# A change to a kernel

A Trainium2 kernel in raw Bass. Each change is traced through the code before it is run; then its result is given, and at the end why.

## The inputs

From the reference program:

~~~python
D_MODEL = 1024
BATCH = 1
SEQ = 256
DEPTH = 4
N_MIXERS = 3
SB_HEADS = 16
SB_HEAD_DIM = D_MODEL // SB_HEADS
SB_BLOCK = 128
SSD_EXPAND = 2
SSD_D_INNER = SSD_EXPAND * D_MODEL
SSD_HEAD_DIM = 64
SSD_HEADS = SSD_D_INNER // SSD_HEAD_DIM
SSD_GROUPS = 8
SSD_HPG = SSD_HEADS // SSD_GROUPS
SSD_STATE = 128
SSD_CONV = 4
SSD_CHUNK = 128
SSD_CONV_DIM = SSD_D_INNER + 2 * SSD_GROUPS * SSD_STATE
SSD_IN_DIM = SSD_D_INNER + SSD_CONV_DIM + SSD_HEADS
SSD_NORM_GROUP = SSD_D_INNER // SSD_GROUPS
SC_WIDTH = 3
D_FF = 2816
RMS_EPS = 1e-6
N_SB_LAYERS = (DEPTH + 2) // 3
N_SSD_LAYERS = (DEPTH + 1) // 3
N_SC_LAYERS = DEPTH // 3
kernel_name = "hybrid_sb_ssd_shortconv_macaron"
_drawn_inputs = setup_inputs
def setup_inputs(seed: int = 0) -> dict:
    key = jax.random.key(seed)
    ks = jax.random.split(key, 24)
    f32 = jnp.float32
    def wn(k, shape, fan_in):
        return jax.random.normal(k, shape, f32) * (fan_in ** -0.5)
    def gain(k, shape):
        return 1.0 + 0.01 * jax.random.normal(k, shape, f32)
    dt0 = jnp.exp(jax.random.uniform(ks[14], (N_SSD_LAYERS, SSD_HEADS), f32)
                  * (np.log(0.1) - np.log(0.001)) + np.log(0.001))
    dt_bias = dt0 + jnp.log(-jnp.expm1(-dt0))
    return {
        "x": jax.random.normal(ks[0], (BATCH, SEQ, D_MODEL), f32),
        "ffn1_norm": gain(ks[1], (DEPTH, D_MODEL)),
        "ffn1_w_gu": wn(ks[2], (DEPTH, D_MODEL, 2 * D_FF), D_MODEL),
        "ffn1_w_down": wn(ks[3], (DEPTH, D_FF, D_MODEL), D_FF),
        "mix_norm": gain(ks[4], (DEPTH, D_MODEL)),
        "ffn2_norm": gain(ks[5], (DEPTH, D_MODEL)),
        "ffn2_w_gu": wn(ks[6], (DEPTH, D_MODEL, 2 * D_FF), D_MODEL),
        "ffn2_w_down": wn(ks[7], (DEPTH, D_FF, D_MODEL), D_FF),
        "sb_w_qkv": wn(ks[8], (N_SB_LAYERS, D_MODEL, 3 * D_MODEL), D_MODEL),
        "sb_w_o": wn(ks[9], (N_SB_LAYERS, D_MODEL, D_MODEL), D_MODEL),
        "ssd_w_in": wn(ks[10], (N_SSD_LAYERS, D_MODEL, SSD_IN_DIM), D_MODEL),
        "ssd_conv_w": wn(ks[11], (N_SSD_LAYERS, SSD_CONV, SSD_CONV_DIM), SSD_CONV),
        "ssd_conv_b": 0.01 * jax.random.normal(ks[12], (N_SSD_LAYERS, SSD_CONV_DIM), f32),
        "ssd_dt_bias": dt_bias,
        "ssd_a_log": jnp.log(jax.random.uniform(ks[15], (N_SSD_LAYERS, SSD_HEADS), f32, 1.0, 16.0)),
        "ssd_d": gain(ks[16], (N_SSD_LAYERS, SSD_HEADS)),
        "ssd_norm": gain(ks[17], (N_SSD_LAYERS, SSD_D_INNER)),
        "ssd_w_out": wn(ks[18], (N_SSD_LAYERS, SSD_D_INNER, D_MODEL), SSD_D_INNER),
        "sc_w_in": wn(ks[19], (N_SC_LAYERS, D_MODEL, 3 * D_MODEL), D_MODEL),
        "sc_conv_w": wn(ks[20], (N_SC_LAYERS, SC_WIDTH, D_MODEL), SC_WIDTH),
        "sc_w_out": wn(ks[21], (N_SC_LAYERS, D_MODEL, D_MODEL), D_MODEL),
        "final_norm": gain(ks[22], (D_MODEL,)),
    }
def setup_inputs(seed=0):
    import zlib
    import numpy as np
    out = dict(_drawn_inputs(seed))
    spreads = {}
    factors = {'ffn1_norm': 5.483,
     'mix_norm': 2.973,
     'ffn2_norm': 7.427,
     'ssd_conv_b': 26.811,
     'ssd_d': 64.0,
     'ssd_norm': 56.256,
     'final_norm': 31.819}
    for name, (base, spread) in spreads.items():
        noise = np.random.default_rng([zlib.crc32(name.encode()), seed]).standard_normal(out[name].shape)
        drawn = base * np.exp(spread * noise) if base else spread * noise
        out[name] = __import__('jax').numpy.asarray(drawn.astype(out[name].dtype))
    for name, factor in factors.items():
        out[name] = (out[name] * factor).astype(out[name].dtype)
    return out
~~~

## The kernel

This version passes the check below. Parts that the changes do not touch are left out, as marked.

~~~python
from contextlib import ExitStack
import concourse.bass as bass
from concourse import mybir
F32 = mybir.dt.float32
F32R = mybir.dt.float32r
ACT = mybir.ActivationFunctionType
ALU = mybir.AluOpType
P = 128
SEQ, D, DFF = 256, 1024, 2816
HALVES = SEQ // P
KD = D // P
NB = D // 512
QUARTERS = NB * HALVES
EPS = 1e-6
HEADS, HEAD_DIM = 16, 64
HEADS_PER_J = 4
SSD_IN, SSD_INNER, SSD_G, SSD_HPG, SSD_P, SSD_N = 6176, 2048, 8, 4, 64, 128
# ... lines 18 to 20 left out
ARENA = 16000
LOG_EXP_SET = 6
BLOCK = 2048
# ... lines 24 to 63 left out
PHASES = [("ffn", 0, 0), ("attention", 0, 0), ("ffn", 0, 1),
# ... lines 65 to 68 left out
def build_trunk(nc, x, ffn1_norm, ffn1_w_gu, ffn1_w_down, mix_norm, ffn2_norm, ffn2_w_gu,
# ... lines 70 to 72 left out
    base, total = [], 0
# ... lines 74 to 78 left out
    def nth(kind, p):
        return sum(1 for k, _, _ in PHASES[:p] if k == kind)
    def before(p, **per_phase):
        return sum(per_phase.get(k, 0) for k, _, _ in PHASES[:p])
    def rows_before(p):
        return before(p, attention=1, ssd=1, conv=1)
    def raw_base(p):
        return before(p, ssd=3 * SSD_G, conv=2 * KD)
    def chan_base(p):
        return before(p, ssd=4 * SSD_G, conv=KD)
    def tap_base(p):
        return before(p, ssd=3 * 4 * SSD_G, conv=SC_W * KD)
    def tap_count(p, g, c, i):
        return tap_base(p) + 12 * g + 6 * (c // 2) + 2 * (i - 1) + c % 2 + 1
# ... lines 93 to 101 stand in the diff
        bounds = (0, 0, 2, 5, 9, 12, 16)
        return list(range(bounds[i], bounds[i + 1]))
    def out_blocks(kind):
        return {"attention": (12, 2), "ssd": (25, 4), "conv": (16, 2)}[kind]
    def rows(w, r0, nr, c0, nc_):
        return w[r0:r0 + nr * P, c0:c0 + nc_].rearrange("(k p) c -> p k c", p=P)
    def mixer_block(kind, index, i):
        if kind == "attention":
# ... lines 110 to 119 left out
        if kind == "ssd":
# ... lines 121 to 132 left out
            kq, n = divmod(i - 25, NB)
# ... lines 134 to 139 left out
        kh, n = divmod(i - 16, NB)
# ... lines 141 to 186 left out
    with ctx:
        ctx.enter_context(nc.allow_non_contiguous_dma(reason="parameter rows"))
        def sb(name, shape, dt=F32):
            return ctx.enter_context(nc.sbuf_tensor(name, shape, dt))
        def sem(name):
            return ctx.enter_context(nc.semaphore(name))
# ... lines 193 to 196 left out
        xt_hi = sb("xt_hi", [P, KD, SEQ], F32R)
        xt_lo = sb("xt_lo", [P, KD, SEQ], F32R)
        mt_hi = sb("mt_hi", [P, 2 * KD, SEQ], F32R)
        mt_lo = sb("mt_lo", [P, 2 * KD, SEQ], F32R)
# ... lines 201 to 215 left out
        rstd_row = sb("rstd_row", [P, SEQ])
        neg_half = sb("neg_half", [P, 2])
        arena = sb("arena", [P, ARENA])
        FFN_SLOTS = STAGE_SLOTS - SSD_STAGE_SLOTS
        TOP = ARENA - FFN_SLOTS * BLOCK
        stage += [arena[:, TOP + BLOCK * i:TOP + BLOCK * (i + 1)] for i in range(FFN_SLOTS)]
        used = [0]
        def area(n, fresh=False):
            if fresh:
                used[0] = 0
            v = arena[:, used[0]:used[0] + n]
            used[0] += n
            assert used[0] <= ARENA, used[0]
            return v
        xg = area(QUARTERS * 512, True).rearrange("p (i c) -> p i c", i=QUARTERS)
        xn = area(HALVES * D).rearrange("p (h c) -> p h c", h=HALVES)
        squares = area(QUARTERS * 512).rearrange("p (i c) -> p i c", i=QUARTERS)
        sg, hid = squares[:, 0:2, :], squares[:, 2:4, :]
        p1 = area(512)
        p5 = area(512)
        p57 = area(512)
        p16 = area(512)
        assert used[0] + 3 * P + D <= TOP
# ... lines 239 to 253 stand in the diff
            "p (c g r l) -> p c g r l", g=SSD_G, c=2, r=SSD_HPG)
        z_sb = area(HALVES * SSD_INNER).rearrange("p (h c) -> p h c", h=HALVES)
        chan = area(4 * SEQ).rearrange("p (c t) -> p c t", c=4)
        xdt = area(2 * 256).rearrange("p (h c) -> p h c", h=2)
        xd = area(2 * 256).rearrange("p (h c) -> p h c", h=2)
        x_end = area(256)
        h_prev = x_end
        b_tok = area(P)
        cb = area(2 * P).rearrange("p (c l) -> p c l", c=2)
        y_sb = area(2 * 256).rearrange("p (h c) -> p h c", h=2)
# ... lines 264 to 285 left out
        yss = sb("yss", [P, 2])
        yms = sb("yms", [P, 4])
        yrstd = sb("yrstd", [P, 2])
        bank = [ctx.enter_context(nc.psum_tensor(f"bank{i}", [P, 512], F32)) for i in range(8)]
# ... lines 290 to 295 stand in the diff
        hi_done = sem("hi_done")
        lo_done = sem("lo_done")
        block_used = sem("block_used")
        x_in = [sem(f"x_in{n}") for n in range(NB)]
# ... lines 300 to 313 left out
        diag_done = sem("diag_done")
        xs_scaled = sem("xs_scaled")
        xs2_hi_done = sem("xs2_hi_done")
        xs2_lo_done = sem("xs2_lo_done")
# ... lines 318 to 323 left out
        xt_lo_done = sem("xt_lo_done")
# ... lines 325 to 338 left out
        mt_ps = sem("mt_ps")
        mt_src = sem("mt_src")
        mt_hi_done = sem("mt_hi_done")
        mt_lo_done = sem("mt_lo_done")
# ... lines 343 to 346 left out
        xd_done = sem("xd_done")
        z_silu = sem("z_silu")
        v_ps, v_done = sem("v_ps"), sem("v_done")
        qk_ps, qk_done = sem("qk_ps"), sem("qk_done")
# ... lines 351 to 356 stand in the diff
        acum_t_done, seg_out = sem("acum_t_done"), sem("seg_out")
        seg_in = [sem(f"seg_in{q}") for q in range(4)]
        zz_ps, zz_done = sem("zz_ps"), sem("zz_done")
        raw_ps, tap_first, tap_done, chan_done = sem("raw_ps"), sem("tap_first"), sem("tap_done"), sem("chan_done")
# ... lines 361 to 371 left out
        def acc_wait(eng, p, i):
            kind = PHASES[p][0]
            if i == 3:
                eng.wait_ge(block_used, base[p + 1])
            elif kind == "ffn":
                eng.wait_ge(acc_ready, before(p, ffn=3, attention=2, ssd=2, conv=2) + i + 1)
            elif i == 1:
                eng.wait_ge(block_used, base[p + 1] - 1)
            else:
                eng.wait_ge(acc_ready, before(p, ffn=3, attention=2, ssd=2, conv=2) + i // 2 + 1)
# ... lines 382 to 398 left out
        CBIAS = YNORM + SSD_INNER // P
        SCTAPS = CBIAS + SSD_CONV_DIM // P
        @block.sync
        def _(sp):
# ... lines 403 to 414 left out
            def load(m):
# ... lines 416 to 421 left out
                dst, done = stage[slot], stage_in[slot]
# ... lines 423 to 460 left out
        def _(pool):
            pool.memset(ident[:, :], 0.0).then_inc(const_zero, 1)
            pool.wait_ge(const_zero, 1)
            pool.affine_select(out=ident[:, :], in_=ident[:, :], compare_op=ALU.not_equal, fill=1.0,
                               base=0, pattern=[[-1, P]], channel_multiplier=1).then_inc(const_done, 1)
# ... lines 466 to 473 left out
            pool.affine_select(out=upper[:, :], in_=upper[:, :], compare_op=ALU.is_ge, fill=0.0,
                               base=0, pattern=[[1, P]], channel_multiplier=-1).then_inc(const_done, 1)
            pool.affine_select(out=neg_lower[:, :], in_=neg_lower[:, :], compare_op=ALU.is_ge, fill=0.0,
                               base=0, pattern=[[-1, P]], channel_multiplier=1).then_inc(const_done, 1)
            pool.affine_select(out=keep[:, :], in_=keep[:, :], compare_op=ALU.is_gt, fill=0.0,
                               base=0, pattern=[[1, P]], channel_multiplier=-1).then_inc(const_done, 1)
            pool.affine_select(out=bar[:, :], in_=bar[:, :], compare_op=ALU.is_gt, fill=-1e30,
                               base=0, pattern=[[1, P]], channel_multiplier=-1).then_inc(const_done, 1)
# ... lines 482 to 484 left out
            def root(mean, t, result, step_sem, first, done, scale):
                pool.tensor_scalar(t[:, 2:4], mean, scale, EPS, ALU.mult, ALU.add).then_inc(step_sem, 1)
                pool.wait_ge(step_sem, first)
                pool.tensor_tensor(result, t[:, 2:4], neg_half[:, :], ALU.pow).then_inc(done, 1)
            def phase_rstd(p):
                pool.wait_ge(sq_done, QUARTERS * (p + 1))
                pool.tensor_tensor(ms[:, 0:2], ss[:, 0:2], ss[:, 2:4], ALU.add).then_inc(rms_step, 1)
                pool.wait_ge(rms_step, 2 * p + 1)
                root(ms[:, 0:2], ms, rstd[:, :], rms_step, 2 * p + 2, rstd_done, 1.0 / D)
# ... lines 494 to 496 left out
                if PHASES[p][0] == "ffn":
                    pool.tensor_scalar(half_rstd[:, :], rstd[:, :], 0.5, None, ALU.mult).then_inc(half_done, 1)
                    return
                if rows_before(p) >= 1:
                    pool.wait_ge(row_ps, rows_before(p))
# ... lines 502 to 507 stand in the diff
                for u in range(N_UNITS):
                    if UNITS[u] != "S":
                        continue
                    b22 = rows(w_gu, 512, 4, unit_col(u), 512)
                    other, to = home[p, u, "B12"][0], home[p, u, "B11"][0]
                    pool.wait_ge(w_summed, 2 * sums_before(nth("ffn", p), u) + SUM_STEP["A1"])
                    pool.dma_start(stage[other][:, :].rearrange("p (k c) -> p k c", k=4), b22,
                                   accum_op=ALU.add).then_inc(a3_in, 16)
                    pool.wait_ge(lo_done, base[p] + FFN_ORDER.index((u, "A1")) + 1)
                    pool.dma_start(stage[to][:, :].rearrange("p (k c) -> p k c", k=4), b22,
                                   accum_op=ALU.add).then_inc(a2_in, 16)
            for p in range(n_phases + 1):
                phase_rstd(p)
                if p < n_phases and PHASES[p][0] == "ffn":
                    weight_sums(p)
                if p < n_phases and PHASES[p][0] == "ssd":
                    def y_root(g):
                        pool.wait_ge(y_act, 2 * (g + 1))
                        root(yss[:, :], yms, yrstd[:, :], y_pool, g + 1, y_rstd, 1.0 / (SSD_INNER // SSD_G))
                    pool.wait_ge(xs2_lo_done, QUARTERS)
                    pool.wait_ge(acum_t_done, 1)
# ... lines 529 to 534 stand in the diff
                    for g in range(SSD_G):
                        if g >= 1:
                            y_root(g - 1)
                        pool.wait_ge(tok_dve, 2 * g + 1)
                        pool.wait_ge(decay_done, SSD_G + g + 1)
                        for c in range(2):
                            d = decay[:, c, g, :, :]
                            pool.tensor_tensor(d, d, cb[:, c:c + 1, :].to_broadcast([P, SSD_HPG, P]),
                                               ALU.mult).then_inc(wdec_done, 1)
                    y_root(SSD_G - 1)
        @block.scalar
        def _(act):
            def split(n):
                if n >= total:
                    return
                s, q, c = slot_of[n], n % SPLIT_SLOTS, block_columns(n)
                p = max(r for r in range(n_phases) if base[r] <= n)
                u, name = FFN_ORDER[n - base[p]] if PHASES[p][0] == "ffn" else (0, None)
                sums = sums_before(nth("ffn", p), u)
                if name in SUM_STEP:
                    act.wait_ge(w_summed, len(SUM_STEP) * sums + SUM_STEP[name])
                elif name == "A2":
                    act.wait_ge(a2_in, 16 * (sums + 1))
                elif name == "A3":
                    act.wait_ge(a3_in, 16 * (sums + 1))
                else:
                    act.wait_ge(stage_in[s], loaded[n])
                if n >= SPLIT_SLOTS:
                    act.wait_ge(block_used, n - SPLIT_SLOTS + 1)
                act.activation(w_hi[q][:, 0:c], stage[s][:, 0:c], ACT.Copy).then_inc(hi_done, 1)
# ... lines 565 to 600 left out
            def ffn(p):
                f, b0 = nth("ffn", p), base[p]
                def silu(u, i, cols, source):
                    if u == 0:
                        act.wait_ge(rstd_done, p + 1)
                    for h in range(HALVES):
# ... lines 607 to 609 left out
                        act.activation(sg[:, h, 0:cols], source(h), ACT.Silu,
                                       scale=rstd[:, h:h + 1]).then_inc(silu_done, 1)
# ... lines 612 to 648 left out
                for i in range(len(FFN_ORDER)):
                    if i == 2 and p == 0:
                        act.wait_ge(par_ps, 2)
                        act.activation(par[:, N_NORM:], tb[0][:, 0:N_TAP + N_REST], ACT.Copy).then_inc(par_sb, 1)
# ... lines 653 to 659 left out
            def attention(p):
# ... lines 661 to 665 left out
                act.add_instruction(mybir.InstLoadActFuncSet(
                    act_func_set_id=LOG_EXP_SET, name=nc.get_next_instruction_name(),
                    engine=mybir.EngineType.Activation))
                for n in range(NB):
                    for h in range(HALVES):
                        if h == 0:
# ... lines 672 to 701 stand in the diff
                        act.activation(sp_hi[:, h % 3, :], softplus[:, h % 2, :], ACT.Copy).then_inc(sp_hi_done, 1)
# ... lines 703 to 725 stand in the diff
                    act.activation(acum[:, :], tb[1][:, 0:CH], ACT.Copy).then_inc(dt_act, 1)
                    act.wait_ge(dt_act, 5)
                    act.activation(e_off[:, :], acum[:, SSD_HEADS:CH], ACT.Exp).then_inc(dt_act, 1)
                    act.wait_ge(dt_dve, 10)
                    act.activation(to_end[:, :], dts[:, 7, 0:SSD_HEADS], ACT.Exp).then_inc(dt_act, 1)
                def z_copy(n, halves=(0, 1)):
                    for h in halves:
                        if h == 0:
                            act.wait_ge(zz_ps, n + 1)
                        else:
                            act.wait_ge(block_used, b0 + 2 * n + 3)
                        act.activation(z_sb[:, h, 512 * n:512 * (n + 1)], up[h][:, :], ACT.Copy,
                                       scale=rstd[:, h:h + 1]).then_inc(zz_done, 1)
                def decay_exp(s):
                    act.wait_ge(seg_done, SSD_HPG * (s + 1))
                    d = decay[:, s // SSD_G, s % SSD_G, :, :]
                    act.activation(d, d, ACT.Exp).then_inc(decay_done, 1)
                z_copy(0, (0,))
                act.wait_ge(dt_dve, 1)
                act.activation(dts[:, 1, :], dts[:, 0, :], ACT.Abs).then_inc(dt_act, 1)
                act.wait_ge(dt_act, 1)
                act.activation(dts[:, 2, :], dts[:, 1, :], ACT.Exp, scale=-1.0).then_inc(dt_act, 1)
                act.wait_ge(dt_act, 2)
                act.activation(dts[:, 3, :], dts[:, 2, :], ACT.Ln, bias=1.0).then_inc(dt_act, 1)
                act.wait_ge(bc_in, 48)
                act.activation(dts[:, 8, 0:SSD_HEADS], a_log_bc[:, :], ACT.Exp).then_inc(dt_act, 1)
# ... lines 752 to 761 left out
                def conv_first(g, c):
# ... lines 763 to 770 left out
                    act.activation(chan[:, c, :], bank[c][:, 0:SEQ], ACT.Identity,
                                   bias=par[:, CBIAS + k:CBIAS + k + 1], scale=par[:, t:t + 1]).then_inc(tap_first, 1)
# ... lines 773 to 790 left out
                def y_hi(g):
                    act.wait_ge(mt_ps, mtp_base(p) + g + 1)
                    for c in range(2):
                        k = YNORM + 2 * g + c
                        last = act.activation(mt_hi[:, 2 * g + c, :], up[0][:, c * SEQ:(c + 1) * SEQ], ACT.Copy,
                                              scale=par[:, k:k + 1])
# ... lines 797 to 854 left out
        def _(dve):
            def split(n):
                if n >= total:
                    return
                s, q, c = slot_of[n], n % SPLIT_SLOTS, block_columns(n)
                dve.wait_ge(hi_done, n + 1)
                dve.tensor_tensor(w_lo[q][:, 0:c], stage[s][:, 0:c], w_hi[q][:, 0:c].bitcast(F32),
                                  ALU.subtract).then_inc(lo_done, 1)
# ... lines 863 to 916 left out
            def ffn(p):
# ... lines 918 to 968 left out
                def released(u, name, i):
# ... lines 970 to 976 left out
                    elif name == "B21":
                        dve.wait_ge(block_used, b0 + i + 1)
# ... lines 979 to 983 left out
                    elif name == "A4":
                        dve.wait_ge(block_used, b0 + i + 1)
# ... lines 986 to 995 left out
                for i in range(len(FFN_ORDER)):
# ... lines 997 to 1002 left out
                    if i + 2 < len(FFN_ORDER):
# ... lines 1004 to 1006 left out
                        elif name == "A3" and not BY_DMA:
                            weight_sum(u, "A2")
                        elif name == "B21":
                            weight_sum(u, "A4")
                    if i == 2 and N_SUMS:
                        x_sums_lo()
            def attention(p):
                a, b0 = nth("attention", p), base[p]
# ... lines 1015 to 1039 stand in the diff
                for j in range(4):
                    split(b0 + 8 + 2 * j)
# ... lines 1042 to 1049 stand in the diff
                        if h >= 2:
# ... lines 1051 to 1057 stand in the diff
                                          ALU.mult).then_inc(sp_masked, 1)
                        dve.wait_ge(sp_hi_done, H + 1)
                        dve.tensor_tensor(sp_lo[:, h % 3, :], softplus[:, h % 2, :], sp_hi[:, h % 3, :].bitcast(F32),
                                          ALU.subtract).then_inc(sp_done, 1)
                        if m == 2 and j < 3:
# ... lines 1063 to 1071 stand in the diff
            def ssd(p):
                b0 = base[p]
                split(b0 + 2)
                row = lambda k: dts[:, k, :]
                both = lambda v: v.unsqueeze(1).to_broadcast([P, 2, SSD_HEADS])
                pair = lambda v: v.rearrange("p (c h) -> p c h", c=2)
                dve.wait_ge(row_done, rows_before(p) + 1)
                for i in range(QUARTERS):
                    h = i % 2
# ... lines 1081 to 1095 stand in the diff
                for h in range(HALVES):
                    cols = slice(SSD_HEADS * h, SSD_HEADS * (h + 1))
                    mm = dve.scalar_tensor_tensor(row(0)[:, cols], bank[1][:, cols], rstd[:, h:h + 1], dt_bias_bc[:, :],
                                                  ALU.mult, ALU.add)
                mm.then_inc(dt_dve, 1)
                dve.wait_ge(dt_act, 3)
                chain(dt_dve, 2, dve.tensor_scalar(row(4), row(2), 1.0, None, ALU.add))
                chain(dt_dve, 3, dve.tensor_scalar(row(5), row(4), 1.0, None, ALU.subtract))
                chain(dt_dve, 4, dve.tensor_tensor(row(1), row(2), row(5), ALU.subtract))
# ... lines 1105 to 1109 left out
                dve.scalar_tensor_tensor(pair(row(0)), pair(row(6)), -1.0, both(dts[:, 8, 0:SSD_HEADS]),
                                         ALU.mult, ALU.mult).then_inc(dt_dve, 1)
# ... lines 1112 to 1114 left out
                dve.tensor_tensor(dta_lo[:, :], row(0), dta_hi[:, :].bitcast(F32), ALU.subtract).then_inc(dta_split, 1)
                def segments(s):
                    c, g = divmod(s, SSD_G)
                    dve.wait_ge(seg_in[2 * c + g // 4], 16)
                    for r in range(SSD_HPG):
                        col = SSD_HEADS * c + SSD_HPG * g + r
                        dve.tensor_scalar(decay[:, c, g, r, :], decay[:, c, g, r, :],
                                          acum[:, col:col + 1], 0.0, ALU.subtract, ALU.min).then_inc(seg_done, 1)
                split(b0 + 4)
# ... lines 1124 to 1129 stand in the diff
                        segments(s)
                    split(b0 + 6 + i)
                def taps(g, c0):
                    for i in range(1, SSD_CONV):
                        for c in (c0, c0 + 1):
# ... lines 1135 to 1139 left out
                            dve.scalar_tensor_tensor(chan[:, c, i:SEQ], bank[c][:, 0:SEQ - i], par[:, t:t + 1],
                                                     chan[:, c, i:SEQ], ALU.mult, ALU.add).then_inc(tap_done, 1)
                def heads(v):
                    return v.rearrange("p (r d) -> p r d", r=SSD_HPG)
                def y_rows(g):
# ... lines 1145 to 1147 left out
                    dve.tensor_tensor(y_sb[:, 0, :], up[0][:, 0:256], xd[:, 0, :], ALU.add).then_inc(y_step, 1)
                    dve.tensor_tensor(heads(y_sb[:, 1, :]), heads(up[1][:, 256:512]),
                                      by_column(e_off[:, h0:h0 + SSD_HPG], SSD_P), ALU.mult).then_inc(y_step, 1)
# ... lines 1151 to 1153 left out
                    dve.tensor_tensor(y_sb[:, :, :], y_sb[:, :, :], z_sb[:, :, 256 * g:256 * (g + 1)],
                                      ALU.mult).then_inc(y_step, 1)
                def y_lo(g):
                    dve.wait_ge(mt_hi_done, mt_base(p) + g + 1)
# ... lines 1158 to 1162 left out
                    last.then_inc(mt_lo_done, 1)
# ... lines 1164 to 1245 left out
        def _(pe):
            PASSES = ((0, 0), (0, 1), (1, 0))
# ... lines 1248 to 1253 left out
            def w_stationary(out_, x_, w, passes, start, stop):
                for a, b in passes:
                    mm = pe.matmul(out_, w[b], x_[a], start=start and (a, b) == (0, 0), stop=stop and (a, b) == (1, 0),
                                   skip_group_check=True)
# ... lines 1258 to 1296 left out
            def ffn(p):
# ... lines 1298 to 1315 left out
                def first_block(n, kh):
                    for passes in parts_of(True):
                        for h in range(HALVES):
# ... lines 1319 to 1322 left out
                            for k in range(4):
                                mm = x_stationary(bank[4 + h][:, :], x_pair(4 * kh + k, h * P, P), w_pair(n, 512 * k, 512),
                                                  passes, start=kh == 0 and k == 0, stop=kh == 1 and k == 3)
# ... lines 1326 to 1412 left out
            def out_part(p, kq, nb, h, ks=range(4)):
                kind = PHASES[p][0]
                first, nk = out_blocks(kind)
                n, i = base[p] + first + NB * kq + nb, 2 * nb + h
# ... lines 1417 to 1423 stand in the diff
                    t = (slice(None), 4 * kq + k, slice(h * P, (h + 1) * P))
                    mm = x_stationary(acc(i)[:, :], (mt_hi[t], mt_lo[t]), w_pair(n, 512 * k, 512), PASSES,
                                      start=kq == 0 and k == 0, stop=kq == nk - 1 and k == 3)
                if ks[-1] < 3:
                    return
                if h == 1:
                    mm.then_inc(block_used, 1)
                elif kq == nk - 1:
                    mm.then_inc(acc_ready, 1)
                if kq == nk - 1:
                    entry_early(p + 1, i)
            def out_projection(p, from_kq=0):
                for kq in range(from_kq, out_blocks(PHASES[p][0])[1]):
# ... lines 1437 to 1446 stand in the diff
                a, b0 = nth("attention", p), base[p]
                for nb in range(NB):
                    for kh in range(2):
                        n = b0 + 2 * nb + kh
                        block_in(n)
                        if nb == 0:
                            pe.wait_ge(xt_hi_done, QUARTERS * p + 2 * kh + 2)
                        else:
                            pe.wait_ge(row_done, rows_before(p) + 1)
                        for passes in parts_of(nb == 0):
                            if passes == PASSES[2:]:
                                pe.wait_ge(xt_lo_done, QUARTERS * p + 2 * kh + 2)
                            for h in range(HALVES):
# ... lines 1460 to 1465 left out
                                if nb == 0 and kh == 0 and h == 0 and PASSES[0] in passes:
                                    entry_last(p)
                        mm.then_inc(block_used, 1)
                        if nb == 0 and kh == 0:
                            rstd_to_row(p)
                def qk_slice(j, s):
                    kh, c = divmod(s, 4)
                    n = b0 + 4 + 2 * j + kh
# ... lines 1474 to 1482 stand in the diff
                    pe.wait_ge(qk_done, 4 * (4 * a + j + 1))
                    if h >= 3:
                        pe.wait_ge(log_att_done, H - 2)
                    elif h == 0:
# ... lines 1487 to 1494 stand in the diff
                              skip_group_check=True).then_inc(z_ps, 1)
                def cumulate(h):
                    H = HEADS * a + h
# ... lines 1498 to 1500 left out
                    z = z_bank[h % 3]
                    for part in (sp_hi, sp_lo):
                        pe.matmul(z[:, 0:SEQ + P], neg_lower_r[:, :], part[:, h % 3, :], start=False, stop=True,
                                  skip_group_check=True)
                    for part in (sp_hi, sp_lo):
                        mm = pe.matmul(z[:, P:SEQ], neg_ones_r[:, :], part[:, h % 3, SEQ:SEQ + P], start=False, stop=True,
                                       skip_group_check=True)
                    mm.then_inc(cum_ps, 1)
# ... lines 1509 to 1532 stand in the diff
                for h in range(HEADS):
                    j, m = divmod(h, HEADS_PER_J)
                    if j < 3:
                        qk_slice(j + 1, 2 * m)
# ... lines 1537 to 1555 left out
            def ssd(p):
# ... lines 1557 to 1560 left out
                def dt_block():
                    block_in(b0 + 1)
                    pe.wait_ge(xt_lo_done, QUARTERS * (p + 1))
# ... lines 1564 to 1567 left out
                    mm.then_inc(block_used, 1)
# ... lines 1569 to 1584 left out
                for nb in range(4):
                    for kh in range(2):
# ... lines 1587 to 1590 left out
                        for passes in parts_of(n == b0):
                            for h in range(HALVES):
# ... lines 1593 to 1598 left out
                                for k in range(4):
                                    mm = x_stationary(up[h][:, :], z_pair(4 * kh + k, h), w_pair(n, 512 * k, 512),
                                                      passes, start=kh == 0 and k == 0, stop=kh == 1 and k == 3)
# ... lines 1602 to 1754 left out
~~~

## The check

Each version is built for the chip and then run in the instruction-level simulator with its race detector on. The run must end, and the outputs must be finite and agree with the reference within bounds. A version can fail by a data race, a semaphore race, a deadlock, NaN or inf, wrong values, a read of memory that it has not written, or a refusal by the build. The simulator fills memory that was never written with NaN and refuses most reads of bytes that still belong to an earlier tile.

## Change 1, to the kernel above

~~~diff
--- before.py
+++ after.py
@@ -93,9 +93,9 @@
     def src_base(p):
         return before(p, conv=KD)
     def mt_base(p):
-        return before(p, attention=4, ssd=SSD_G, conv=KD)
+        return before(p, attention=KD, ssd=SSD_G, conv=KD)
     def mtp_base(p):
-        return before(p, attention=4, ssd=SSD_G)
+        return before(p, attention=KD, ssd=SSD_G)
     def ssd_chunk(g, c):
         return (2 * g, 2 * g + 1, SSD_INNER // P + g, SSD_INNER // P + SSD_G + g)[c]
     def sets_beside(i):
@@ -239,15 +239,13 @@
         x_sum = xn.rearrange("p h (s c) -> p (h s) c", s=2)
         par_rows = area(3 * P).rearrange("p (t c) -> p t c", t=3)
         final_gain = area(D)
-        v_sb = area(HALVES * D, True).rearrange("p (h c) -> p h c", h=HALVES)
+        v_sb = area(HALVES * 2 * D, True).rearrange("p (h c) -> p h c", h=HALVES)
         q_t = area(2 * 2 * SEQ).rearrange("p (b c t) -> p b c t", b=2, c=2)
-        k_t = area(2 * 2 * SEQ).rearrange("p (b c t) -> p b c t", b=2, c=2)
-        z_abs = area(2 * 384).rearrange("p (b c) -> p b c", b=2)
-        z_exp = area(2 * 384).rearrange("p (b c) -> p b c", b=2)
-        z_ln = area(2 * 384).rearrange("p (b c) -> p b c", b=2)
+        k_t = area(2 * 4 * SEQ).rearrange("p (b c e t) -> p b c e t", b=2, c=2, e=2)
+        z_soft = area(2 * 384).rearrange("p (b c) -> p b c", b=2)
         softplus = area(2 * 384).rearrange("p (b c) -> p b c", b=2)
-        log_att = area(2 * 384).rearrange("p (b c) -> p b c", b=2)
         att = area(2 * 384).rearrange("p (b c) -> p b c", b=2)
+        assert used[0] <= TOP
         CH = 2 * SSD_HEADS
         seg_rows = nc.dram_tensor("seg_rows", (CH, P), F32).ap()
         decay = area(SSD_G * 2 * SSD_HPG * P, True).rearrange(
@@ -290,6 +288,8 @@
         up = bank[4:6]
         tb = bank[6:8]
         z_bank = bank[4:7]
+        def o_bank(pair):
+            return bank[3] if pair in (1, 3, 5) else bank[7]
         def acc(i):
             return bank[i]
         stage_in = [sem(f"stage_in{i}") for i in range(STAGE_SLOTS)]
@@ -351,6 +351,7 @@
         z_ps, abs_done, exp_done, ln_done = sem("z_ps"), sem("abs_done"), sem("exp_done"), sem("ln_done")
         sp_step, sp_masked, sp_hi_done, sp_done = sem("sp_step"), sem("sp_masked"), sem("sp_hi_done"), sem("sp_done")
         const_rounded = sem("const_rounded")
+        padded = sem("padded")
         cum_ps, log_att_done, att_done = sem("cum_ps"), sem("log_att_done"), sem("att_done")
         dt_act, dt_dve = sem("dt_act"), sem("dt_dve")
         cum2_ps, seg_done, decay_done = sem("cum2_ps"), sem("seg_done"), sem("decay_done")
@@ -502,6 +503,14 @@
                 for h in range(HALVES):
                     pool.tensor_scalar(rstd_diag[:, h, :], ident[:, :], rstd[:, h:h + 1], None,
                                        ALU.mult).then_inc(diag_done, 1)
+                if PHASES[p][0] == "attention":
+                    pool.wait_ge(xt_lo_done, QUARTERS * (p + 1))
+                    pool.wait_ge(diag_done, 2 * rows_before(p) + 2)
+                    n_pad = 3 * nth("attention", p)
+                    pool.memset(k_t.rearrange("p b c e t -> p (b c e t)"), 0.0).then_inc(padded, 1)
+                    for h in range(HALVES):
+                        pool.wait_ge(padded, n_pad + h + 1)
+                        pool.memset(v_sb[:, h, :].rearrange("p (q s) -> p q s", s=256)[:, :, 64:192], 0.0).then_inc(padded, 1)
             def weight_sums(p):
                 _, layer, index = PHASES[p]
                 w_gu = (ffn1_w_gu, ffn2_w_gu)[index][layer]
@@ -529,6 +538,8 @@
                     pool.dma_start(seg_rows, acum_t[:, :]).then_inc(seg_out, 16)
                     pool.wait_ge(seg_out, 16)
                     for q in range(4):
+                        if q >= 1:
+                            pool.wait_ge(block_used, base[p] + 4 + q)
                         rows_ = seg_rows[16 * q:16 * (q + 1), :].rearrange("(a h) l -> a (h l)", a=1)
                         pool.dma_start(decay[:, q // 2, 4 * (q % 2):4 * (q % 2 + 1), :, :].rearrange("p g r l -> p (g r l)"),
                                        rows_.to_broadcast([P, 16 * P])).then_inc(seg_in[q], 16)
@@ -672,30 +683,31 @@
                             act.wait_ge(v_ps, NB * a + n + 1)
                         else:
                             act.wait_ge(block_used, b0 + 2 * n + 2)
-                        act.activation(v_sb[:, h, 512 * n:512 * (n + 1)], bank[4 + 2 * n + h][:, :],
+                        act.activation(v_sb[:, h, D * n:D * (n + 1)].rearrange("p (q s c) -> p q s c", q=4, s=4)[:, :, 0:4:3, :],
+                                       bank[4 + 2 * n + h][:, :].rearrange("p (q e c) -> p q e c", q=4, e=2),
                                        ACT.Copy, scale=rstd[:, h:h + 1]).then_inc(v_done, 1)
                     split(b0 + 4 + 2 * n)
                     split(b0 + 5 + 2 * n)
                 def attend(h):
                     act.wait_ge(log_att_done, HEADS * a + h + 1)
-                    act.activation(att[:, h % 2, :], log_att[:, h % 2, :], ACT.Exp).then_inc(att_done, 1)
-                def o_hi(j):
-                    act.wait_ge(mt_ps, mtp_base(p) + j + 1)
-                    act.activation(mt_hi[:, 2 * j:2 * j + 2, :], tb[1][:, :].rearrange("p (j t) -> p j t", j=2),
+                    act.activation(att[:, h % 2, :], att[:, h % 2, :], ACT.Exp).then_inc(att_done, 1)
+                def o_hi(pair):
+                    act.wait_ge(mt_ps, mtp_base(p) + pair + 1)
+                    act.activation(mt_hi[:, pair, :], o_bank(pair)[:, 0:SEQ],
                                    ACT.Copy).then_inc(mt_hi_done, 1)
                 for j in range(4):
                     split(b0 + 8 + 2 * j)
                     for m in range(HEADS_PER_J):
                         h = HEADS_PER_J * j + m
                         H = HEADS * a + h
-                        if j >= 1 and m == 3:
-                            o_hi(j - 1)
+                        if h >= 5 and h % 2:
+                            o_hi((h - 5) // 2)
                         act.wait_ge(z_ps, H + 1)
-                        act.activation(z_abs[:, h % 2, :], z_bank[h % 3][:, 0:384], ACT.Abs).then_inc(abs_done, 1)
+                        act.activation(z_soft[:, h % 2, :], z_bank[h % 3][:, 0:384], ACT.Abs).then_inc(abs_done, 1)
                         act.wait_ge(abs_done, H + 1)
-                        act.activation(z_exp[:, h % 2, :], z_abs[:, h % 2, :], ACT.Exp, scale=-1.0).then_inc(exp_done, 1)
+                        act.activation(z_soft[:, h % 2, :], z_soft[:, h % 2, :], ACT.Exp, scale=-1.0).then_inc(exp_done, 1)
                         act.wait_ge(exp_done, H + 1)
-                        act.activation(z_ln[:, h % 2, :], z_exp[:, h % 2, :], ACT.Ln, bias=1.0).then_inc(ln_done, 1)
+                        act.activation(z_soft[:, h % 2, :], z_soft[:, h % 2, :], ACT.Ln, bias=1.0).then_inc(ln_done, 1)
                         if h >= 2:
                             attend(h - 2)
                         act.wait_ge(sp_masked, H + 1)
@@ -703,23 +715,24 @@
                         if m == (1 if j < 3 else 3):
                             split(b0 + 9 + 2 * j)
                 attend(HEADS - 2)
+                o_hi(6)
+                split(b0 + 16)
                 attend(HEADS - 1)
-                o_hi(3)
-                for i in (16, 17):
-                    split(b0 + i)
+                o_hi(7)
+                split(b0 + 17)
             def ssd(p):
                 b0 = base[p]
                 split(b0 + 2)
                 rstd_row_copy(p)
+                split(b0 + 3)
+                act.add_instruction(mybir.InstLoadActFuncSet(
+                    act_func_set_id=LOG_EXP_SET, name=nc.get_next_instruction_name(),
+                    engine=mybir.EngineType.Activation))
                 for i in range(QUARTERS):
                     h, n = i % 2, i // 2
                     act.wait_ge(xs_scaled, i + 1)
                     act.activation(xt_hi[:, 4 * n:4 * (n + 1), h * P:(h + 1) * P],
                                    xg[:, i, :].rearrange("p (k t) -> p k t", k=4), ACT.Copy).then_inc(xs2_hi_done, 1)
-                split(b0 + 3)
-                act.add_instruction(mybir.InstLoadActFuncSet(
-                    act_func_set_id=LOG_EXP_SET, name=nc.get_next_instruction_name(),
-                    engine=mybir.EngineType.Activation))
                 def small_vectors():
                     act.wait_ge(cum2_ps, 1)
                     act.activation(acum_t[:, :], tb[0][0:CH, 0:P], ACT.Copy).then_inc(acum_t_done, 1)
@@ -1015,25 +1028,33 @@
                 for i in range(2, 8):
                     split(b0 + i)
                 def qk_scale(j, c):
-                    if c < 3:
-                        dve.wait_ge(qk_ps, 3 * (4 * a + j) + c + 1)
+                    if c < 2:
+                        dve.wait_ge(qk_ps, 3 * (4 * a + j) + 2)
                     else:
                         dve.wait_ge(block_used, b0 + 4 + 2 * j + 2)
-                    dst = (q_t if c < 2 else k_t)[:, j % 2, c % 2, :]
-                    dve.scalar_tensor_tensor(dst, bank[c][:, 0:SEQ], HEAD_DIM ** -0.5 if c < 2 else 1.0,
-                                             rstd_row[:, :], ALU.mult, ALU.mult).then_inc(qk_done, 1)
+                    qk = bank[c // 2][:, SEQ * (c % 2):SEQ * (c % 2 + 1)]
+                    if c < 2:
+                        dve.scalar_tensor_tensor(q_t[:, j % 2, c, :], qk, HEAD_DIM ** -0.5,
+                                                 rstd_row[:, :], ALU.mult, ALU.mult).then_inc(qk_done, 1)
+                        return
+                    if j == 0:
+                        dve.wait_ge(padded, 3 * a + 1)
+                    for e in range(2):
+                        r = slice(HEAD_DIM * e, HEAD_DIM * (e + 1))
+                        mm = dve.tensor_tensor(k_t[r, j % 2, c % 2, e, :], qk[r, :], rstd_row[r, :], ALU.mult)
+                    mm.then_inc(qk_done, 1)
                 def weigh(h):
                     dve.wait_ge(cum_ps, HEADS * a + h + 1)
-                    e = log_att[:, h % 2, :].rearrange("p (b c) -> p b c", b=3)
+                    e = att[:, h % 2, :].rearrange("p (b c) -> p b c", b=3)
                     z = z_bank[h % 3][:, 0:384].rearrange("p (b c) -> p b c", b=3)
                     dve.scalar_tensor_tensor(e[:, 0:3:2, :], z[:, 0:3:2, :], 0.0,
                                              bar[:, :].unsqueeze(1).to_broadcast([P, 2, P]), ALU.min, ALU.add)\
                        .then_inc(sp_step, 1)
                     dve.tensor_scalar(e[:, 1, :], z[:, 1, :], 0.0, None, ALU.min).then_inc(log_att_done, 1)
-                def o_lo(j):
-                    dve.wait_ge(mt_hi_done, mt_base(p) + j + 1)
-                    dve.tensor_tensor(mt_lo[:, 2 * j:2 * j + 2, :], tb[1][:, :].rearrange("p (j t) -> p j t", j=2),
-                                      mt_hi[:, 2 * j:2 * j + 2, :].bitcast(F32), ALU.subtract).then_inc(mt_lo_done, 1)
+                def o_lo(pair):
+                    dve.wait_ge(mt_hi_done, mt_base(p) + pair + 1)
+                    dve.tensor_tensor(mt_lo[:, pair, :], o_bank(pair)[:, 0:SEQ],
+                                      mt_hi[:, pair, :].bitcast(F32), ALU.subtract).then_inc(mt_lo_done, 1)
                 dve.wait_ge(row_done, rows_before(p) + 1)
                 for c in range(4):
                     qk_scale(0, c)
@@ -1042,8 +1063,8 @@
                     for m in range(HEADS_PER_J):
                         h = HEADS_PER_J * j + m
                         H = HEADS * a + h
-                        if j >= 1 and m == 3:
-                            o_lo(j - 1)
+                        if h >= 5 and h % 2:
+                            o_lo((h - 5) // 2)
                         if j < 3 and m >= 2:
                             qk_scale(j + 1, 2 * m - 4)
                             qk_scale(j + 1, 2 * m - 3)
@@ -1051,7 +1072,7 @@
                             weigh(h - 2)
                         dve.wait_ge(ln_done, H + 1)
                         dve.scalar_tensor_tensor(softplus[:, h % 2, :], z_bank[h % 3][:, 0:384], 0.0,
-                                                 z_ln[:, h % 2, :], ALU.max, ALU.add).then_inc(sp_step, 1)
+                                                 z_soft[:, h % 2, :], ALU.max, ALU.add).then_inc(sp_step, 1)
                         dve.wait_ge(sp_step, HEADS * 2 * a + h + 1 + max(0, h - 1))
                         diag = softplus[:, h % 2, :].rearrange("p (b c) -> p b c", b=3)[:, 0:3:2, :]
                         dve.tensor_tensor(diag, diag, keep[:, :].unsqueeze(1).to_broadcast([P, 2, P]),
@@ -1063,9 +1084,10 @@
                             split(b0 + 9 + 2 * j)
                 weigh(HEADS - 2)
                 split(b0 + 15)
+                o_lo(6)
                 weigh(HEADS - 1)
-                o_lo(3)
                 split(b0 + 16)
+                o_lo(7)
             def chain(semaphore, value, instruction):
                 instruction.then_inc(semaphore, 1)
                 dve.wait_ge(semaphore, value)
@@ -1081,15 +1103,9 @@
                     x4 = xg[:, i, :].rearrange("p (k t) -> p k t", k=4)
                     dve.tensor_tensor(x4, x4, rstd_row[:, h * P:(h + 1) * P].unsqueeze(1).to_broadcast([P, 4, P]),
                                       ALU.mult).then_inc(xs_scaled, 1)
-                for i in range(QUARTERS):
-                    h, n = i % 2, i // 2
-                    t = (slice(None), slice(4 * n, 4 * (n + 1)), slice(h * P, (h + 1) * P))
-                    dve.wait_ge(xs2_hi_done, i + 1)
-                    dve.tensor_tensor(xt_lo[t], xg[:, i, :].rearrange("p (k t) -> p k t", k=4),
-                                      xt_hi[t].bitcast(F32), ALU.subtract).then_inc(xs2_lo_done, 1)
-                split(b0 + 3)
                 dve.wait_ge(block_used, b0 + 2)
                 dve.tensor_copy(dt_chan, bank[0][0:SSD_HEADS, 0:SEQ]).then_inc(dt_copied, 1)
+                split(b0 + 3)
                 dve.wait_ge(rstd_done, p + 1)
                 dve.wait_ge(bc_in, 48)
                 dve.wait_ge(dt_turned, 1)
@@ -1124,6 +1140,12 @@
                 dve.wait_ge(dt_act, 5)
                 dve.tensor_tensor(dts[:, 7, 0:SSD_HEADS], tb[1][:, CH:CH + SSD_HEADS],
                                   acum[:, 0:SSD_HEADS], ALU.subtract).then_inc(dt_dve, 1)
+                for i in range(QUARTERS):
+                    h, n = i % 2, i // 2
+                    t = (slice(None), slice(4 * n, 4 * (n + 1)), slice(h * P, (h + 1) * P))
+                    dve.wait_ge(xs2_hi_done, i + 1)
+                    dve.tensor_tensor(xt_lo[t], xg[:, i, :].rearrange("p (k t) -> p k t", k=4),
+                                      xt_hi[t].bitcast(F32), ALU.subtract).then_inc(xs2_lo_done, 1)
                 split(b0 + 5)
                 for i in range(6):
                     for s in sets_beside(i):
@@ -1417,7 +1439,7 @@
                 if h == 0 and ks[0] == 0:
                     block_in(n)
                 if h == 0 and kind == "attention":
-                    pe.wait_ge(mt_lo_done, mt_base(p) + 2 * kq + ks[-1] // 2 + 1)
+                    pe.wait_ge(mt_lo_done, mt_base(p) + 4 * kq + ks[-1] + 1)
                 elif h == 0 and ks[0] == 0:
                     pe.wait_ge(mt_lo_done, mt_base(p) + (4 if kind == "conv" else 2) * (kq + 1))
                 for k in ks:
@@ -1437,10 +1459,10 @@
                     for nb in range(NB):
                         for h in range(HALVES):
                             out_part(p, kq, nb, h)
-            def by_channel(n, kh, c, width, out_, signal, passes=PASSES):
+            def by_channel(n, kh, c, width, out_, signal, passes=PASSES, opens_bank=True):
                 for k in range(4):
                     mm = w_stationary(out_, x_pair(4 * kh + k), w_pair(n, width * k + P * c, P), passes,
-                                      start=kh == 0 and k == 0, stop=kh == 1 and k == 3)
+                                      start=opens_bank and kh == 0 and k == 0, stop=kh == 1 and k == 3)
                 if signal is not None:
                     mm.then_inc(signal, 1)
             def attention(p):
@@ -1474,9 +1496,9 @@
                     if c == 0:
                         block_in(n)
                     if kh == 0 and j >= 1:
-                        pe.wait_ge(qk_done, 4 * (4 * a + j - 1) + c + 1)
-                    by_channel(n, kh, c, 512, bank[c][:, 0:SEQ],
-                               block_used if c == 3 else (qk_ps if kh == 1 else None))
+                        pe.wait_ge(qk_done, 4 * (4 * a + j - 1) + 2 * (c // 2 + 1))
+                    by_channel(n, kh, c, 512, bank[c // 2][:, SEQ * (c % 2):SEQ * (c % 2 + 1)],
+                               block_used if c == 3 else (qk_ps if kh == 1 else None), opens_bank=c % 2 == 0)
                 def scores(h):
                     j, m = divmod(h, HEADS_PER_J)
                     H = HEADS * a + h
@@ -1487,8 +1509,9 @@
                         pe.wait_ge(v_done, 4 * a + 2)
                     elif h == 2:
                         pe.wait_ge(v_done, 4 * a + 3)
-                    r = HEAD_DIM * (m % 2)
-                    kk, qq = k_t[r:r + HEAD_DIM, j % 2, m // 2, :], q_t[r:r + HEAD_DIM, j % 2, m // 2, :]
+                    if h == 0:
+                        pe.wait_ge(padded, 3 * (a + 1))
+                    kk, qq = k_t[:, j % 2, m // 2, m % 2, :], q_t[:, j % 2, m // 2, :]
                     z = z_bank[h % 3]
                     pe.matmul(z[:, 0:SEQ], kk[:, 0:P], qq, start=True, stop=True, skip_group_check=True)
                     pe.matmul(z[:, SEQ:SEQ + P], kk[:, P:SEQ], qq[:, P:SEQ], start=False, stop=True,
@@ -1509,24 +1532,25 @@
                 def values(h):
                     j, m = divmod(h, HEADS_PER_J)
                     pe.wait_ge(att_done, HEADS * a + h + 1)
-                    if m == 0:
+                    pair = h // 2
+                    if h == 0:
                         pe.wait_ge(v_done, 4 * (a + 1))
-                        if j >= 1:
-                            pe.wait_ge(mt_lo_done, mt_base(p) + j)
+                    if h % 2 == 0 and pair >= 2:
+                        pe.wait_ge(mt_lo_done, mt_base(p) + (pair if pair == 7 else pair - 1))
                     w = att[:, h % 2, :]
-                    v = lambda kb: v_sb[:, kb, h * HEAD_DIM:(h + 1) * HEAD_DIM]
-                    r, c = HEAD_DIM * (m % 2), SEQ * (m // 2)
-                    o = tb[1][r:r + HEAD_DIM, :]
-                    pe.matmul(o[:, c:c + SEQ], v(0), w[:, 0:SEQ], start=True, stop=True, skip_group_check=True)
-                    mm = pe.matmul(o[:, c + P:c + SEQ], v(1), w[:, SEQ:SEQ + P], start=False, stop=True,
-                                   skip_group_check=True)
-                    if m == HEADS_PER_J - 1:
+                    v = lambda kb: v_sb[:, kb, P * h:P * (h + 1)]
+                    o = o_bank(pair)[:, 0:SEQ]
+                    pe.matmul(o[:, 0:SEQ], v(0), w[:, 0:SEQ], start=h % 2 == 0, stop=True, skip_group_check=True)
+                    mm = pe.matmul(o[:, P:SEQ], v(1), w[:, SEQ:SEQ + P], start=False, stop=True, skip_group_check=True)
+                    if h % 2:
                         mm.then_inc(mt_ps, 1)
                 def fill(parts):
                     for e in parts:
                         kq, i, ks = (0, e // 2, range(2 * (e % 2), 2 * (e % 2) + 2)) if e < 8 else (1, e - 8, range(2))
-                        if kq == 0:
-                            pe.wait_ge(qk_done, 4 * (4 * a + 3) + i + 1)
+                        if kq == 0 and i < 2:
+                            pe.wait_ge(qk_done, 4 * (4 * a + 3) + 2 * (i + 1))
+                        elif kq == 0 and i == 3:
+                            pe.wait_ge(mt_lo_done, mt_base(p) + 6)
                         out_part(p, kq, i // 2, i % 2, ks)
                 for s in range(8):
                     qk_slice(0, s)
~~~

### Trace

1. Hunks in order.
- `mt_base`, `mtp_base`: attention counts KD = 8 instead of 4.
- Arena: `v_sb` doubles, `k_t` gains axis e, `z_abs`/`z_exp`/`z_ln` become `z_soft`, `log_att` merges into `att`, new assert.
- `o_bank(pair)`: bank 3 or 7. New semaphore `padded`.
- Pool: memsets of `k_t` and the `v_sb` gaps; block_used waits before the `seg_in` DMAs of q = 1..3.
- ACT attention: strided V copy, in-place chains, per-pair `o_hi`, `split(b0 + 16)` before the last attend.
- ACT ssd: split and table load ahead of the xs2 copies.
- DVE attention: `qk_scale` from banks 0 and 1, per-pair `o_lo`, `weigh` into `att`. DVE ssd: `xt_lo` work moves after the dt chain.
- PE: `out_part` wait, `opens_bank`, `qk_slice`, `scores`, `values`, `fill`.

2. Bases. `o_hi` and `o_lo` run for pairs 0..7: at h = 5, 7, ..., 15 the pair is 0..5, then 6 and 7 after the loop. That is eight increments each of `mt_hi_done` and `mt_lo_done`. `values` increments `mt_ps` for odd h, also eight times. KD = 8 agrees.

3. Arena in words: `v_sb` 0..4096, `q_t` ..5120, `k_t` ..7168, `z_soft` ..7936, `softplus` ..8704, `att` ..9472. The earlier assert already holds 8192 + 384 + 1024 = 9600 <= TOP, so 9472 fits and misses the FFN stage slots.

4. Does the Pool memset hit live bytes? `k_t` covers half of `squares`, plus `p1` and `p5`; `v_sb` covers `xg` and `xn`. Pool has waited `sq_done` for all quarters, then `wait_ge(xt_lo_done, QUARTERS * (p + 1))`. The squares are written and the transposed x is split by then, and the previous FFN's sums feed that x. The printed lines leave no reader. At the far end, the next entry's writes over `q_t`, `k_t` and `v_sb` follow `out_part` calls of the final loop, whose matmuls come after values(15), and the Trainium skill says matmuls complete in program order.

5. Padding coverage. V copy n, half h writes 1024 columns viewed q=4, s=4, c=64, at s = 0 and 3: columns 0:64 and 192:256 of each 256. The memset writes 64:192. The union is complete and the pieces are disjoint. Head h reads P*h..P*(h+1): even heads see [V, 0], odd heads [0, V]. `padded` rises by 3 per attention; scores(0) waits 3*(a+1) and DVE waits 3a+1 before its first K write. Pool's own waits are n_pad+1 and n_pad+2, each met by the memset before.

6. K halves. e=0 writes partitions 0:64, e=1 writes 64:128; the other halves stay zero for both j%2 buffers. The operands are one PSUM and one SBUF tensor, same partitions, so no two-PSUM-input or quadrant fault. With 128-row contraction the zero half removes the other head from `q_t`. Finite and right.

7. Do two accumulations in bank 0 disturb each other? c=0, kh=0, k=0 carries the start flag and clears the whole bank's bits. c=1 never starts; its columns 256..511 are clear, so its first write overwrites and later ones add. This is the skill's idiom of setting `first_mm` only on the first matmul in the bank, with disjoint columns. At kh=1 nothing starts.

8. Could DVE read bank 0 while PE writes c=1? The q wait is `3 * (4 * a + j) + 2`, after c=0 and c=1 at kh=1. For K it is block_used after c=3. Refill waits qk_done +2 for bank 0 and +4 for bank 1, the counts for both readers. At m=2, slices 4 and 5 are the ones DVE needs, as before, so no new cycle.

9. Value banks. Pair 2 (bank 7) waits mt_lo 1, pair 3 (bank 3) waits 2, pair 4 waits 3, pair 5 waits 4, pair 6 waits 5, pair 7 (bank 7 again) waits 7, i.e. pair 6 read. The even head starts; the odd head adds zeros on the other half. Bank 7's V was drained by v_done 4*(a+1). In `fill`, bank 3 waits mt_lo 6, which is pair 5; banks 0 and 1 wait for the qk reads; bank 2 has no owner now.

10. Cycle through o_hi? Old o_hi(j-1) at h = 4j+3 needed values(4j-1), four heads behind. New o_hi at h needs values(h-4), the same distance. values(2p) needs o_lo(p-2) at DVE h = 2p+1, earlier than the old 4j+3 for values(4j). Tail: o_hi(6) needs values(13), whose att comes at ACT h=15; values(14) then needs o_lo(6). No cycle there.

11. Fill placement is in left-out lines. Pieces 0..3 need mt_lo 4, from o_lo(3) at h=11, as old o_lo(1). Pieces 8 and up need 6, from o_lo(5) at h=15, as old o_lo(2). Pieces 6 and 7 now also need 6, stricter than before: if they sit ahead of scores(14) this would hang. Likewise ACT's `split(b0 + 16)` now precedes attend(15), and waits block_used b0+17-SPLIT_SLOTS; that constant and the call order are not printed. Both stay open, without evidence against them.

12. In-place chains. Abs, Exp and Ln each wait the preceding completion; DVE reads `z_soft` before sp_masked, and ACT waits sp_masked(h) before Abs(h+2). That closes. `att`: weigh(h) writes `att[h % 2]`, which values(h-2) reads. weigh waits cum_ps(h) and holds ln_done up to h+1. It is safe if values(h-2) is issued before cumulate(h). The earlier writer was attend(h), behind z_ps(h+2), a looser need. attend(h-2) precedes sp_hi_done(h), so ACT is ordered. The PE order lies in the left-out lines: a real exposure, not a shown fault.

13. ssd. ACT's hi copies keep their xs_scaled wait; the table load still precedes Abs/Exp/Ln. DVE's xt_lo reads `xg`, which decay overlays, but Pool waits `xs2_lo_done` before the seg DMAs. xt_lo now follows dt_act 5, hence cum2; `z_copy` scales all z by rstd, so the z blocks use unscaled x and should not need xs2 before cum2. The PE lines are left out.

14. Pool pacing: q=1 waits b0+5, q=2 b0+6, q=3 b0+7. segments(4) comes at i=2, when DVE has split through b0+7; segments(8) at i=3, through b0+8; segments(12) at i=5, through b0+10. The needed blocks are already split on DVE, so these waits can be met.

15. `out_part` waits: kq=0 halves need 2 and 4, kq=1 halves 6 and 8, matching `mt_hi[:, 4 * kq + k]` by pair.

16. Weighing: every printed count, bank and byte range agrees. The riskiest new access is weigh(h) over `att[h % 2]`, ordered by `dve.wait_ge(cum_ps, ...)` provided values(h-2) goes first on PE; next come the stricter fill wait and the moved split. The forecast is a pass, with a race on `att` or a hang in the tail as the alternatives.

Verdict before the run: it passes the check (chance of passing: 66 in 100).

### Result

The version passed the check. It also gave the right result on a Trainium2 chip.

## Why change 1 passed

A near version failed with a data race:

~~~text
PsumBankConflict: PSUM bank conflict (core 0): Activation READ(bank7) and the earlier PE WRITE(bank7) both use PSUM bank 7, partitions 0-31, and nothing orders them: the earlier instruction is PE instruction #1207 and engine Activation is only synchronized with PE instructions through #1175.
Prior Instruction I-8672 :  PE Matmult out=[dt.float32@bank7_set+384:[[512, 128], [1, 128]]] in=[dt.float32@arena_set+8960:[[16000, 128], [1, 128]], dt.float32@arena_set+2304:[[16000, 128], [1, 128]]] start_tensor_calc=False stop_tensor_calc=True tile_size=(128, 128) tile_position=(0, 0) 
[cut]
~~~

From that version to this one (the hunks that bear on the fault; 2 others are left out):

~~~diff
--- before.py
+++ after.py
@@ -289,4 +289,6 @@
         tb = bank[6:8]
         z_bank = bank[4:7]
+        def o_bank(pair):
+            return bank[3] if pair in (1, 3, 5) else bank[7]
         def acc(i):
             return bank[i]
@@ -692,5 +694,5 @@
                 def o_hi(pair):
                     act.wait_ge(mt_ps, mtp_base(p) + pair + 1)
-                    act.activation(mt_hi[:, pair, :], tb[1][:, SEQ * (pair % 2):SEQ * (pair % 2 + 1)],
+                    act.activation(mt_hi[:, pair, :], o_bank(pair)[:, 0:SEQ],
                                    ACT.Copy).then_inc(mt_hi_done, 1)
                 for j in range(4):
@@ -1027,10 +1029,11 @@
                     split(b0 + i)
                 def qk_scale(j, c):
-                    if c < 3:
-                        dve.wait_ge(qk_ps, 3 * (4 * a + j) + c + 1)
+                    if c < 2:
+                        dve.wait_ge(qk_ps, 3 * (4 * a + j) + 2)
                     else:
                         dve.wait_ge(block_used, b0 + 4 + 2 * j + 2)
+                    qk = bank[c // 2][:, SEQ * (c % 2):SEQ * (c % 2 + 1)]
                     if c < 2:
-                        dve.scalar_tensor_tensor(q_t[:, j % 2, c, :], bank[c][:, 0:SEQ], HEAD_DIM ** -0.5,
+                        dve.scalar_tensor_tensor(q_t[:, j % 2, c, :], qk, HEAD_DIM ** -0.5,
                                                  rstd_row[:, :], ALU.mult, ALU.mult).then_inc(qk_done, 1)
                         return
@@ -1051,5 +1054,5 @@
                 def o_lo(pair):
                     dve.wait_ge(mt_hi_done, mt_base(p) + pair + 1)
-                    dve.tensor_tensor(mt_lo[:, pair, :], tb[1][:, SEQ * (pair % 2):SEQ * (pair % 2 + 1)],
+                    dve.tensor_tensor(mt_lo[:, pair, :], o_bank(pair)[:, 0:SEQ],
                                       mt_hi[:, pair, :].bitcast(F32), ALU.subtract).then_inc(mt_lo_done, 1)
                 dve.wait_ge(row_done, rows_before(p) + 1)
@@ -1494,7 +1497,7 @@
                         block_in(n)
                     if kh == 0 and j >= 1:
-                        pe.wait_ge(qk_done, 4 * (4 * a + j - 1) + c + 1)
-                    by_channel(n, kh, c, 512, bank[c][:, 0:SEQ],
-                               block_used if c == 3 else (qk_ps if kh == 1 else None))
+                        pe.wait_ge(qk_done, 4 * (4 * a + j - 1) + 2 * (c // 2 + 1))
+                    by_channel(n, kh, c, 512, bank[c // 2][:, SEQ * (c % 2):SEQ * (c % 2 + 1)],
+                               block_used if c == 3 else (qk_ps if kh == 1 else None), opens_bank=c % 2 == 0)
                 def scores(h):
                     j, m = divmod(h, HEADS_PER_J)
@@ -1534,8 +1537,8 @@
                         pe.wait_ge(v_done, 4 * (a + 1))
                     if h % 2 == 0 and pair >= 2:
-                        pe.wait_ge(mt_lo_done, mt_base(p) + pair - 1)
+                        pe.wait_ge(mt_lo_done, mt_base(p) + (pair if pair == 7 else pair - 1))
                     w = att[:, h % 2, :]
                     v = lambda kb: v_sb[:, kb, P * h:P * (h + 1)]
-                    o = tb[1][:, SEQ * (pair % 2):SEQ * (pair % 2 + 1)]
+                    o = o_bank(pair)[:, 0:SEQ]
                     pe.matmul(o[:, 0:SEQ], v(0), w[:, 0:SEQ], start=h % 2 == 0, stop=True, skip_group_check=True)
                     mm = pe.matmul(o[:, P:SEQ], v(1), w[:, SEQ:SEQ + P], start=False, stop=True, skip_group_check=True)
@@ -1545,6 +1548,8 @@
                     for e in parts:
                         kq, i, ks = (0, e // 2, range(2 * (e % 2), 2 * (e % 2) + 2)) if e < 8 else (1, e - 8, range(2))
-                        if kq == 0:
-                            pe.wait_ge(qk_done, 4 * (4 * a + 3) + i + 1)
+                        if kq == 0 and i < 2:
+                            pe.wait_ge(qk_done, 4 * (4 * a + 3) + 2 * (i + 1))
+                        elif kq == 0 and i == 3:
+                            pe.wait_ge(mt_lo_done, mt_base(p) + 6)
                         out_part(p, kq, i // 2, i % 2, ks)
                 for s in range(8):
~~~

The easiest place to break was the bank that takes the values product while the previous pair is still being read. The near version put pair p in `tb[1][:, SEQ * (pair % 2):SEQ * (pair % 2 + 1)]`: different columns, always bank 7. Its wait, `mt_base(p) + pair - 1`, starts at pair 2 and covers reads only through pair p-2.

The message fits head 2, pair 1. Output column 384 is 256 + P, operand 2304 is 2048 + 128 * 2 in `v_sb`, and 8960 is 8704 + 256 in `att`. The Activation read is likely `o_hi(0)`, which knows only pair 0's `mt_ps`.

The deciding rule is in the message and in the Trainium skill's PSUM page: engines must be kept apart by bank and quadrant, not by columns.

Here `return bank[3] if pair in (1, 3, 5) else bank[7]` separates neighbours, so the two-pair lag suffices. Pairs 6 and 7 share bank 7, hence `pair if pair == 7 else pair - 1`: pair 7 waits for seven reads. Bank 3 is free because q and k now use `bank[c // 2]`, and `fill` holds its accumulation there for `mt_lo_done` 6, pair 5's read. The kernel before the change filled the whole bank, then waited for its read.

The trace in hindsight. The forecast was right. Step 9 decided it: its waits 1, 2, 3, 4, 5 and 7 for pairs 2 to 7 recount correctly. It skipped pair 1, which has no `mt_lo_done` wait and is safe from pair 0's read only because it sits in bank 3, and it did not state the bank rule behind the rotation.

Step 11 is false in "Pieces 0..3 need mt_lo 4": piece 0 waits for 2, piece 1 for 4, and pieces 2 and 3 (h = 1) have no such wait of their own. Step 15 has 2 and 4 right.

Steps 4, 11, 12 and 13 rested partly on left-out lines. The pass settles, for the simulator, the fill and split placement and the order of values(h-2) before weigh(h). Step 16 ranked `att` riskiest; the near version broke at bank 7.

To carry over. When a PSUM output is split into column halves so that one is written while the other is read, check that the halves lie in different banks, or that the writer waits for the reader, or that the reader waits for the writes of both halves. Recheck the wait wherever the rotation repeats a bank, as at pairs 6 and 7.
